# Final down-projection tile: second token half accumulated in spare PSUM banks, with the residual, square and statistic hand-offs rearranged to match

A Trainium2 kernel in raw Bass, reviewed for correctness before it was run.

## The reference

~~~python
import math
import jax, jax.numpy as jnp
from jax import lax
import numpy as np
D_MODEL = 2048
BATCH = 1
SEQ = 256
DEPTH = 1
DEC_BATCH = 8
DEC_SEQ = 4
PAST_LEN = 2048
PAGE_SIZE = 128
N_MIXERS = 4
D_MIX = D_MODEL
D_GROUP = D_MIX // N_MIXERS
N_SUB = 4
D_SUB = D_GROUP // N_SUB
N_PROJ = 8
CONV_A_W = 31
POOL_WINDOWS = (2, 4, 8, 16)
POOL_BUF = max(POOL_WINDOWS) - 1
SCONV_W = 3
CHUNK = 128
D_FF = int(math.ceil(D_MODEL * 8 / 3 / 256) * 256)
EPS = 1e-6
kernel_name = "hybrid_conv_pool_sconv_sgu_decoder_step"
def rmsnorm(x, g):
    xf = x.astype(jnp.float32)
    y = xf * lax.rsqrt(jnp.mean(xf * xf, axis=-1, keepdims=True) + EPS)
    return (y * g.astype(jnp.float32)).astype(x.dtype)
def layernorm(x, g, b):
    xf = x.astype(jnp.float32)
    mu = jnp.mean(xf, axis=-1, keepdims=True)
    var = jnp.mean(jnp.square(xf - mu), axis=-1, keepdims=True)
    y = (xf - mu) * lax.rsqrt(var + EPS)
    return (y * g.astype(jnp.float32) + b.astype(jnp.float32)).astype(x.dtype)
def causal_dwconv(buf, z, w):
    width, c = w.shape
    zp = jnp.concatenate([buf.astype(z.dtype), z], axis=1)
    y = lax.conv_general_dilated(zp, w[:, None, :].astype(z.dtype), window_strides=(1,), padding='VALID',
                                 dimension_numbers=('NWC', 'WIO', 'NWC'), feature_group_count=c)
    return y, zp[:, -(width - 1):]
def causal_multiscale_pool(buf, p, pos):
    b, l, c = p.shape
    pp = jnp.concatenate([buf.astype(p.dtype), p], axis=1)
    cs = jnp.cumsum(pp.astype(jnp.float32), axis=1)
    cs = jnp.concatenate([jnp.zeros((b, 1, c), jnp.float32), cs], axis=1)
    off = POOL_BUF + 1
    means = []
    for gi, w in enumerate(POOL_WINDOWS):
        sl = slice(gi * D_SUB, (gi + 1) * D_SUB)
        s = cs[:, off:off + l, sl] - cs[:, off - w:off - w + l, sl]
        cnt = jnp.minimum(pos + 1, w).astype(jnp.float32)[None, :, None]
        means.append(s / cnt)
    mean = jnp.concatenate(means, axis=-1)
    return (mean - p.astype(jnp.float32)).astype(p.dtype), pp[:, -POOL_BUF:]
def chunk_spatial_mix(v, w_s, b_s):
    b, l, c = v.shape
    pad = (-l) % CHUNK
    vp = jnp.pad(v, ((0, 0), (0, pad), (0, 0)))
    n = (l + pad) // CHUNK
    vr = vp.reshape(b, n, CHUNK, N_SUB, D_SUB)
    mask = jnp.tril(jnp.ones((CHUNK, CHUNK), v.dtype))
    z = jnp.einsum('gij,bnjgc->bnigc', w_s * mask[None], vr)
    z = z + jnp.transpose(b_s)[None, None, :, :, None]
    return z.reshape(b, n * CHUNK, c)[:, :l]
def mixing_sublayer(x, buf_a, buf_p, buf_c, pos, norm_mix_g, w_in, conv_a_w, conv_a_b, ln_a_g, ln_a_b,
                    pool_w, pool_scale, sconv_w, sgu_ln_g, sgu_ln_b, sgu_w, sgu_b, out_norm_g, w_out):
    b, l, _ = x.shape
    xn = rmsnorm(x, norm_mix_g)
    proj = jnp.einsum('bld,de->ble', xn, w_in)
    a_val, a_gate, p, c_h, c_b, c_c, d_u, d_v = jnp.split(proj, N_PROJ, axis=-1)
    glu = a_val * jax.nn.sigmoid(a_gate)
    ya, nbuf_a = causal_dwconv(buf_a, glu, conv_a_w)
    ya = jax.nn.silu(layernorm(ya + conv_a_b, ln_a_g, ln_a_b))
    pooled, nbuf_p = causal_multiscale_pool(buf_p, p, pos)
    yb = jnp.einsum('blgc,gcd->blgd', pooled.reshape(b, l, N_SUB, D_SUB), pool_w).reshape(b, l, D_GROUP)
    yb = yb * pool_scale
    yc_conv, nbuf_c = causal_dwconv(buf_c, c_c * c_h, sconv_w)
    yc = c_b * yc_conv
    vn = layernorm(d_v, sgu_ln_g, sgu_ln_b)
    yd = d_u * chunk_spatial_mix(vn, sgu_w, sgu_b)
    mix = jnp.stack([ya, yb, yc, yd], axis=2)
    mix = rmsnorm(mix, out_norm_g.reshape(N_MIXERS, D_GROUP)).reshape(b, l, D_MIX)
    x = x + jnp.einsum('ble,ed->bld', mix, w_out)
    return x, nbuf_a, nbuf_p, nbuf_c, vn
def ffn_sublayer(x, norm_ffn_g, w_gate, w_up, w_down):
    xn = rmsnorm(x, norm_ffn_g)
    h = jax.nn.silu(jnp.einsum('bld,df->blf', xn, w_gate)) * jnp.einsum('bld,df->blf', xn, w_up)
    return x + jnp.einsum('blf,fd->bld', h, w_down)
def setup_inputs(seed: int = 0) -> dict:
    key = jax.random.key(seed)
    ks = jax.random.split(key, 32)
    f32 = jnp.float32
    nrm = lambda k, shape, s: jax.random.normal(k, shape, f32) * s
    return {
        "x_prompt": nrm(ks[0], (BATCH, SEQ, D_MODEL), 1.0),
        "x_sample": nrm(ks[1], (DEC_BATCH, DEC_SEQ, D_MODEL), 1.0),
        "state_conv_a": nrm(ks[2], (DEPTH, DEC_BATCH, CONV_A_W - 1, D_GROUP), 0.5),
        "state_pool": nrm(ks[3], (DEPTH, DEC_BATCH, POOL_BUF, D_GROUP), 1.0),
        "state_sconv": nrm(ks[4], (DEPTH, DEC_BATCH, SCONV_W - 1, D_GROUP), 0.5),
        "norm_mix_g": 1.0 + nrm(ks[5], (DEPTH, D_MODEL), 0.05),
        "w_in": nrm(ks[6], (DEPTH, D_MODEL, N_PROJ * D_GROUP), D_MODEL ** -0.5),
        "conv_a_w": nrm(ks[7], (DEPTH, CONV_A_W, D_GROUP), CONV_A_W ** -0.5),
        "conv_a_b": nrm(ks[8], (DEPTH, D_GROUP), 0.02),
        "ln_a_g": 1.0 + nrm(ks[9], (DEPTH, D_GROUP), 0.05),
        "ln_a_b": nrm(ks[10], (DEPTH, D_GROUP), 0.02),
        "pool_w": nrm(ks[11], (DEPTH, N_SUB, D_SUB, D_SUB), D_SUB ** -0.5),
        "pool_scale": 1.0 + nrm(ks[12], (DEPTH, D_GROUP), 0.1),
        "sconv_w": nrm(ks[13], (DEPTH, SCONV_W, D_GROUP), SCONV_W ** -0.5),
        "sgu_ln_g": 1.0 + nrm(ks[14], (DEPTH, D_GROUP), 0.05),
        "sgu_ln_b": nrm(ks[15], (DEPTH, D_GROUP), 0.02),
        "sgu_w": nrm(ks[16], (DEPTH, N_SUB, CHUNK, CHUNK), CHUNK ** -0.5),
        "sgu_b": 1.0 + nrm(ks[17], (DEPTH, N_SUB, CHUNK), 0.05),
        "out_norm_g": 1.0 + nrm(ks[18], (DEPTH, D_MIX), 0.05),
        "w_out": nrm(ks[19], (DEPTH, D_MIX, D_MODEL), D_MIX ** -0.5),
        "norm_ffn_g": 1.0 + nrm(ks[20], (DEPTH, D_MODEL), 0.05),
        "w_gate": nrm(ks[21], (DEPTH, D_MODEL, D_FF), D_MODEL ** -0.5),
        "w_up": nrm(ks[22], (DEPTH, D_MODEL, D_FF), D_MODEL ** -0.5),
        "w_down": nrm(ks[23], (DEPTH, D_FF, D_MODEL), D_FF ** -0.5),
        "final_norm_g": 1.0 + nrm(ks[24], (D_MODEL,), 0.05),
    }
def reference(x_prompt, x_sample, state_conv_a, state_pool, state_sconv, norm_mix_g, w_in, conv_a_w,
              conv_a_b, ln_a_g, ln_a_b, pool_w, pool_scale, sconv_w, sgu_ln_g, sgu_ln_b, sgu_w, sgu_b,
              out_norm_g, w_out, norm_ffn_g, w_gate, w_up, w_down, final_norm_g):
    b_p, l_p, _ = x_prompt.shape
    pos_p = jnp.arange(l_p, dtype=jnp.int32)
    pos_s = PAST_LEN + jnp.arange(x_sample.shape[1], dtype=jnp.int32)
    dt = x_prompt.dtype
    zero_a = jnp.zeros((b_p, CONV_A_W - 1, D_GROUP), dt)
    zero_p = jnp.zeros((b_p, POOL_BUF, D_GROUP), dt)
    zero_c = jnp.zeros((b_p, SCONV_W - 1, D_GROUP), dt)
    hp, hs = x_prompt, x_sample
    ca_p, ca_s, pl_p, pl_s, sc_p, sc_s, v_s = [], [], [], [], [], [], []
    for l in range(DEPTH):
        params = (norm_mix_g[l], w_in[l], conv_a_w[l], conv_a_b[l], ln_a_g[l], ln_a_b[l], pool_w[l],
                  pool_scale[l], sconv_w[l], sgu_ln_g[l], sgu_ln_b[l], sgu_w[l], sgu_b[l], out_norm_g[l],
                  w_out[l])
        hp, na, npl, nc, _ = mixing_sublayer(hp, zero_a, zero_p, zero_c, pos_p, *params)
        ca_p.append(na); pl_p.append(npl); sc_p.append(nc)
        hs, na, npl, nc, vn = mixing_sublayer(hs, state_conv_a[l], state_pool[l], state_sconv[l], pos_s, *params)
        ca_s.append(na); pl_s.append(npl); sc_s.append(nc); v_s.append(vn)
        hp = ffn_sublayer(hp, norm_ffn_g[l], w_gate[l], w_up[l], w_down[l])
        hs = ffn_sublayer(hs, norm_ffn_g[l], w_gate[l], w_up[l], w_down[l])
    y_prompt = rmsnorm(hp, final_norm_g)
    y_sample = rmsnorm(hs, final_norm_g)
    return (y_prompt, y_sample, jnp.stack(ca_p), jnp.stack(ca_s), jnp.stack(pl_p), jnp.stack(pl_s),
            jnp.stack(sc_p), jnp.stack(sc_s), jnp.stack(v_s))
_drawn_inputs = setup_inputs
def setup_inputs(seed=0):
    import zlib
    import numpy as np
    out = dict(_drawn_inputs(seed))
    spreads = {}
    factors = {'conv_a_b': 3.422, 'ln_a_b': 7.105, 'sgu_ln_b': 2.856, 'sgu_b': 4.098}
    for name, (base, spread) in spreads.items():
        noise = np.random.default_rng([zlib.crc32(name.encode()), seed]).standard_normal(out[name].shape)
        drawn = base * np.exp(spread * noise) if base else spread * noise
        out[name] = __import__('jax').numpy.asarray(drawn.astype(out[name].dtype))
    for name, factor in factors.items():
        out[name] = (out[name] * factor).astype(out[name].dtype)
    return out
~~~

## The kernel before

This version failed with a data race:

~~~text
PsumBankConflict: PSUM bank conflict (core 0): DVE READ(bank0) and the earlier PE WRITE(bank0) both use PSUM bank 0, partitions 0-31, and nothing orders them: the earlier instruction is PE instruction #8690 and engine DVE is only synchronized with PE instructions through #8671. Two engines may not access one 2048-byte PSUM bank within the same 32-partition quadrant at the same time, reads included and whether or not their bytes overlap (here partitions 0-127 on PE and 0-127 on DVE): the bank is one single-ported RAM per partition and the hardware does not arbitrate. On trn2 the NEFF runs to completion and NRT reports TRAINIUM_NC_ERROR_TYPE_PSUM_COLLISION (NRT_EXEC_COMPLETED_WITH_ERR, code 1004), a colliding read can return corrupted data and a colliding Activation or DVE write is mostly dropped; measured for every pairing of a PE write, an Activation read or write and a DVE read or write in one block, clean across quadrants and across banks. Order the two with a semaphore wait, or put them on different banks. (neuron-cc's scheduler fences such pairs, in a pass concourse does not run; Tile serializes the accesses to each PSUM bank.)
Prior Instruction I-6791 :  PE Matmult out=[dt.float32@bank0_set+144:[[512, 128], [1, 144]]] in=[dt.float32r@mh_sb_set+720:[[4608, 128], [1, 144]], dt.float32r@wh_set+3072:[[4096, 128], [1, 128]]] start_tensor_calc=False stop_tensor_calc=False tile_size=(128, 128) tile_position=(0, 0) 
[cut]
~~~

Parts that the change does not touch are left out, as marked.

~~~python
from contextlib import ExitStack
import concourse.bass as bass
from concourse import mybir
from concourse.alu_op_type import AluOpType as ALU
ACT = mybir.ActivationFunctionType
F32 = mybir.dt.float32
F32R = mybir.dt.float32r
P = 128
D = 2048
KD = D // P
SEQ = 256
NB, NS = 8, 4
T = SEQ + NB * NS
GRP = 512
NG = GRP // P
F = 5632
NF = F // GRP
CW = 31
PW = 15
SW = 3
EPS = 1e-6
TK = 2
TILE = TK * GRP
RING = 4
BANKS = 6
XQ = 8
AHEAD = RING - 1
HALF_TILES, EARLY = 2, 6
GA, GS = CW - 1 + SEQ, CW - 1 + NS
PA, PS = PW + SEQ, PW + NS
CA, CS = SW - 1 + SEQ, SW - 1 + NS
GL, PL, CL = GA + NB * GS, PA + NB * PS, CA + NB * CS
A_VAL, A_GATE, POOL, C_H, C_B, C_C, D_U, D_V = range(8)
STRIPS = [A_GATE, A_VAL, POOL, D_V, D_U, C_H, C_C, C_B]
MIX_A, MIX_B, MIX_C, MIX_D = range(4)
OUT_GROUPS = [(0, (MIX_B, MIX_D)), (1, (MIX_B, MIX_D, MIX_C)), (2, (MIX_B, MIX_D, MIX_C)), (3, (MIX_B, MIX_D, MIX_C)),
              (0, (MIX_C, MIX_A)), (1, (MIX_A,)), (2, (MIX_A,)), (3, (MIX_A,))]
HALVES = GRP // (TK * P)
OUT_TILES = [(g, strip, m, half) for g, (strip, mixers) in enumerate(OUT_GROUPS) for m in mixers for half in range(HALVES)]
PER = D // (TK * P)
assert len(OUT_TILES) == (D // GRP) * PER
T_IN = 0
T_OUT = T_IN + len(STRIPS) * PER
T_G0 = T_OUT + (D // GRP) * PER
T_U0 = T_G0 + PER
T_LOOP = T_U0 + PER
PER_DN = GRP // (TK * P)
BODY = 2 * PER + (D // GRP) * PER_DN
T_END = T_LOOP + (NF - 1) * BODY
TILES = T_END + (D // GRP) * PER_DN
S_OUT = len(STRIPS)
S_G0 = S_OUT + len(OUT_GROUPS)
S_U0 = S_G0 + 1
S_LOOP = S_U0 + 1
S_BODY = 2 + D // GRP
S_END = S_LOOP + (NF - 1) * S_BODY
S_ALL = S_END + D // GRP
assert XQ == PER
assert S_BODY * NG % BANKS == 0 and BODY % RING == 0
VECS = [("conv_a_b", NG), ("ln_a_g", NG), ("ln_a_b", NG), ("pool_scale", NG),
        ("sgu_ln_g", NG), ("sgu_ln_b", NG), ("out_norm_g", KD), ("norm_ffn_g", KD), ("final_norm_g", KD),
        ("sconv_w", SW * NG), ("conv_a_w", CW * NG)]
VROW, NV = {}, 0
# ... lines 64 to 66 left out
NORM = {n: i for i, n in enumerate(["s1", "b_rms", "d_var", "d_rms", "c_rms", "a_var", "a_rms", "s2"])}
TAKEN = {n: ("var_used", i + 1) for n, i in NORM.items()}
# ... lines 69 to 72 left out
MISC = ["s1", "b0", "b1", "b2", "b3", "d_mean", "b_rms", "d_var", "vt0", "vt1", "z0", "z1", "z2", "z3",
        "d_rms", "c_rms", "a_mean", "a_var", "a_rms", "s2", "s3a", "s3b"]
STATS = ["s1", "d_mean", "b_rms", "d_var", "d_rms", "c_rms", "a_mean", "a_var", "a_rms", "s2"]
MISC_AT = {name: i for i, name in enumerate(MISC)}
STEPS = {20: 2, 21: 4, 22: 5, 25: 2, 26: 2, 27: 2, 28: 1, 29: 5, 30: 5, 31: 1, 32: 2, 33: 1, 34: 1, 35: 2, 36: 4,
# ... lines 78 to 80 left out
WARM = 9
HT = T // 2
PIECES = [(0, slice(0, 4)), (0, slice(4, 8)), (0, slice(8, 12)), (0, slice(12, 16)),
# ... lines 84 to 86 left out
GROUP_AT = {group_end(g): g for g in range(len(OUT_GROUPS))}
Y_AT = {group_end(NG + m) + 1: m for m in range(D // GRP)}
ROOT_AT = {10: "s1", 36: "b_rms", 40: "d_var", 53: "d_rms", 67: "c_rms", 77: "a_var", 84: "a_rms", T_G0 + 5: "s2"}
IN_PAIR = ("b_rms", "c_rms", "a_rms")
ACROSS = ["b_rms", "d_var", "d_rms", "c_rms", "a_mean", "a_var", "a_rms", "s2"]
LIFT_AT = {34: "b_rms", 37: "d_var", 50: "d_rms", 65: "c_rms", 70: "a_mean", 74: "a_var", 82: "a_rms", T_G0 + 2: "s2"}
def full_at(strip, n):
    return (NG - 1) * strip + n + 1
def use_of(strip, n):
    return NG * strip + n
def hybrid_step(nc, a, o):
    ctx = ExitStack()
    with ctx:
        def sb(name, cols, dt=F32):
            return ctx.enter_context(nc.sbuf_tensor(name, [P, cols], dt))
        def sem(name):
            return ctx.enter_context(nc.semaphore(name))
        def blocks(t, n=NG):
            return t.rearrange("p (n t) -> p n t", n=n)
        gx_sb = sb("x_sb", KD + KD * T)
# ... lines 107 to 111 left out
        X = blocks(x_sb, KD)
        XH, XL = blocks(xh_sb[:, :], KD), blocks(xl_sb[:, :], KD)
        MH, ML = blocks(mh_sb[:, :], KD), blocks(ml_sb[:, :], KD)
        NT = NG * T
# ... lines 116 to 122 left out
        G, PP, C = blocks(g_sb[:, :]), blocks(p_sb[:, :]), blocks(c_sb[:, :])
        SG = blocks(g_sb[:, 0:NT])
        PW_H, PW_L = (blocks(t[:, MIX_C * NT:MIX_C * NT + NG * P]) for t in (mh_sb, ml_sb))
        POOL_H, POOL_L = (t[:, MIX_A * NG:MIX_A * NG + NG, :] for t in (MH, ML))
        HU = blocks(p_sb[:, 0:NT])
        pair = sb("pair", 3 * T)
        LEV, LEV2 = blocks(t4_sq[:, 0:NG * PL]), blocks(vt_sb[:, 0:(NG - 1) * PL], NG - 1)
        B_SUM = blocks(pair[:, 0:2 * T], 2)
        WINDOWS = [t[:, 0:NB * NS * CW].rearrange("p (s r k) -> p s r k", s=NB, r=NS) for t in (t4_sq, vt_sb)]
        norm0 = sb("norm0", 3 * T)
        SETS = [[t[:, i * T:(i + 1) * T] for i in range(3)] for t in (norm0, pair)]
# ... lines 134 to 137 left out
        LOW, HIGH = slice(0, P // 2), slice(P // 2, P)
# ... lines 139 to 142 left out
        ZS, LAG = (vt_sb[:, 2 * GRP + i * NG * NB * NS:2 * GRP + (i + 1) * NG * NB * NS].rearrange("p (g s r) -> p g s r", g=NG, s=NB) for i in range(2))
# ... lines 144 to 146 left out
        CORNER = brow[:, NG * P:].rearrange("p (g e) -> p g e", g=NG)
        inv = sb("inv", NG * PW)
        scrap, eps = sb("scrap", 1), sb("eps", 1)
        WT = blocks(wt[:, :])
        PWV, BROW, INV = blocks(pw[:, :]), blocks(brow[:, 0:NG * P]), blocks(inv[:, :])
# ... lines 152 to 177 left out
        def squares_of(q):
            return (T1, T2, T4, SQ)[q // 2][:, q % 2 * TK:q % 2 * TK + TK, :]
        def last_square(b):
            return (T0, HU, SG, SQ)[b // NG][:, b % NG, :]
        GAINED = blocks(work[:, NT:4 * NT], 3 * NG)
        def gained(bs):
            return T0[:, bs.start - 3 * NG:bs.stop - 3 * NG, :] if bs.start >= 3 * NG else GAINED[:, bs, :]
        Y = x_sb.rearrange("p (h b t) -> p h b t", h=2, b=KD)
        TOKENS = [slice(h * HT, h * HT + HT) for h in range(2)]
        bank = [ctx.enter_context(nc.psum_tensor(f"bank{i}", [P, 512], F32)) for i in range(BANKS + 2)]
# ... lines 188 to 205 left out
        a_cent, a_unit, a_act, a_out = sem("a_cent"), sem("a_unit"), sem("a_act"), sem("a_out")
        squares, x_squares, halved, quartered = sem("squares"), sem("x_squares"), sem("halved"), sem("quartered")
        stat_hi, stat_lo, lifted, summed = (sem(n) for n in ("stat_hi", "stat_lo", "lifted", "summed"))
        short_done, c_scaled, sums_dve = sem("short_done"), sem("c_scaled"), sem("sums_dve")
        pw_hi, pw_lo, pooled_hi, pooled_lo = sem("pw_hi"), sem("pw_lo"), sem("pooled_hi"), sem("pooled_lo")
        scaled = [sem(f"scaled{m}") for m in range(4)]
        mix_hi, mix_lo = [sem(f"mix_hi{m}") for m in range(4)], [sem(f"mix_lo{m}") for m in range(4)]
        conv_s_prod, conv_s_sum, conv_s_bias = (sem(n) for n in ("conv_s_prod", "conv_s_sum", "conv_s_bias"))
        z_biased, x_added, x2_squares, x2_added = (sem(n) for n in ("z_biased", "x_added", "x2_squares", "x2_added"))
        ffn_silu, ffn_scaled = sem("ffn_silu"), sem("ffn_scaled")
        ffn_sig, h_hi, h_lo = sem("ffn_sig"), sem("h_hi"), sem("h_lo")
        a_stored, b_stored, v_stored, c_stored = (sem(n) for n in ("a_stored", "b_stored", "v_stored", "c_stored"))
        half_full, half_added = sem("half_full"), sem("half_added")
        last_sq, y_ready, y_stored = sem("last_sq"), sem("y_ready"), sem("y_stored")
        y_gained, s3_root, polished = sem("y_gained"), sem("s3_root"), [sem(f"polished{h}") for h in range(2)]
        SEMS = {"b_out": b_out, "vt_ready": vt_ready, "var_used": var_used, "d_cent": d_cent, "a_cent": a_cent, "z_biased": z_biased}
        def w_rows(w, row, col):
            return w[row:row + TK * P, col:col + GRP].rearrange("(k p) n -> p k n", k=TK)
        def tile_source(t):
            if t < T_OUT:
                s, kt = divmod(t, PER)
                return w_rows(a["w_in"], kt * TK * P, STRIPS[s] * GRP)
            if t < T_G0:
                _, s, m, half = OUT_TILES[t - T_OUT]
                return w_rows(a["w_out"], m * GRP + half * TK * P, s * GRP)
# ... lines 231 to 241 left out
            return w_down_rows(g, kt)[:, :, s * GRP:(s + 1) * GRP]
        def w_down_rows(g, kt):
            return a["w_down"][bass.ds(g * GRP + kt * TK * P, TK * P), :].rearrange("(k p) n -> p k n", k=TK)
        def slot(buf, t):
            return buf[:, (t % RING) * TILE:(t % RING + 1) * TILE]
        class Chain:
            def __init__(self, eng, s):
                self.eng, self.s, self.n = eng, s, 0
            def __call__(self, ins):
                self.n += 1
                ins.then_inc(self.s, 1)
                self.eng.wait_ge(self.s, self.n)
        def misc_bank(name):
            return bank[BANKS + MISC_AT[name] % 2]
        block = ctx.enter_context(nc.Block())
        def load_half(queue, t, k, landed):
            half = slot(raw, t)[:, k * GRP:(k + 1) * GRP]
            queue.dma_start(half, tile_source(t)[:, k, :]).then_inc(landed, 16)
        @block.sync
        def _(sp):
            def load(t, src, lo_count, landed_in):
                if lo_count is not None:
                    sp.wait_ge(lo_ready, lo_count)
                sp.dma_start(slot(raw, t).rearrange("p (k n) -> p k n", k=TK), src).then_inc(raw_landed[landed_in], 16)
            sp.dma_start(gx_sb[:, 0:KD + T], a["x"][:, 0:KD + T]).then_inc(x0_landed, 16)
            sp.dma_start(gx_sb[:, KD + T:KD + 2 * T], a["x"][:, KD + T:KD + 2 * T]).then_inc(x_landed[0], 16)
            for t in range(1, T_LOOP):
                if t < XQ:
# ... lines 270 to 298 left out
        def _(pool):
# ... lines 300 to 320 left out
            V = T0[:, :, SEQ:T].rearrange("p g (s r) -> p g s r", s=NB)
# ... lines 322 to 330 left out
            pool.tensor_tensor(T2[:, :, SEQ:T].rearrange("p g (s r) -> p g s r", s=NB), ZS,
                               BROW[:, :, 0:NS].unsqueeze(2).to_broadcast([P, NG, NB, NS]), ALU.add).then_inc(zs_ready, 1)
            for b in range(1, KD - NG):
                pool.wait_ge(last_sq, b + 1)
                ins = pool.tensor_tensor(sum_sq, last_square(0) if b == 1 else sum_sq, last_square(b), ALU.add)
                if b == KD - NG - 1:
# ... lines 337 to 340 left out
        def _(act):
# ... lines 342 to 353 left out
            def square(src, ready, count, prior=None):
                act.wait_ge(ready, count)
                if prior is not None:
                    act.wait_ge(stat_lo, STATS.index(prior) + 1)
                act.activation(SQ, src, ACT.Square).then_inc(squares, 1)
            def root(name):
                _, r, t = SETS[name in IN_PAIR]
                act.wait_ge(misc_full, MISC_AT[name] + 1)
                act.activation(r, misc_bank(name)[:, 0:T], ACT.Abs_reciprocal_sqrt, bias=eps[:, :]).then_inc(root_made, 1)
                act.wait_ge(root_made, NORM[name] + 1)
                act.activation(t, r, ACT.Square, scale=0.5 ** 0.5).then_inc(root_ready, 1)
            def lift(name):
                act.wait_ge(quartered, STATS.index(name) + 1)
# ... lines 367 to 381 left out
            def hi_half(t, k):
                act.wait_ge(*((first_landed[t], 16) if k == 0 else (raw_landed[t], 16)))
                half = slice(k * GRP, (k + 1) * GRP)
                act.activation(slot(wh, t)[:, half], slot(raw, t)[:, half], ACT.Copy).then_inc(first_hi if k == 0 else hi_ready, 1)
            def hi_first_half():
                act.wait_ge(first_landed[0], 16)
                for cols, made in ((slice(0, GRP // 2), leading_hi), (slice(GRP // 2, GRP), first_hi)):
                    act.activation(slot(wh, 0)[:, cols], slot(raw, 0)[:, cols], ACT.Copy).then_inc(made, 1)
            act.wait_ge(const_ready, 1)
            table(ACT.Copy)
# ... lines 392 to 403 left out
            for t in range(T_LOOP):
# ... lines 405 to 408 left out
                for q in range(min(2 * t, t + AHEAD), min(2 * t + 2, t + AHEAD + 1, XQ)):
                    act.activation(squares_of(q), X[:, q * TK:q * TK + TK, :], ACT.Square).then_inc(x_squares, 1)
                if t == 4:
                    hi_at(t + AHEAD)
# ... lines 413 to 416 left out
                if t == PER - 1:
                    for n in range(NG):
                        if n < NG - 1:
                            act.wait_ge(banks_full, full_at(0, n))
                        else:
                            act.wait_ge(tile_used, PER)
                        act.activation(T0[:, n, :], bank[use_of(0, n) % BANKS][:, 0:T], ACT.Copy).then_inc(banks_free, 1)
                if t == 11:
                    act.wait_ge(gate_scaled, 1)
# ... lines 426 to 435 left out
                if t == 17:
                    act.wait_ge(banks_free, use_of(1, NG - 1) + 1)
                    act.wait_ge(hist_landed, 64)
                    act.dma_start(o["a"], G[:, :, SEQ:]).then_inc(a_stored, 16)
# ... lines 440 to 448 left out
                if t == 24:
                    act.wait_ge(banks_free, use_of(2, NG - 1) + 1)
                    act.dma_start(o["p"], PP[:, :, SEQ:]).then_inc(b_stored, 16)
                if 30 <= t <= 31:
# ... lines 453 to 478 left out
                if t == 56:
                    act.wait_ge(banks_free, use_of(6, NG - 1) + 1)
                    act.dma_start(o["c"], C[:, :, SEQ:]).then_inc(c_stored, 16)
                    for b in range(NG):
# ... lines 483 to 504 left out
                if t in Y_AT:
                    for b in range(Y_AT[t] * NG, Y_AT[t] * NG + NG):
                        act.wait_ge(banks_free, use_of(S_OUT + NG + b // NG, b % NG) + 1)
                        act.activation(XH[:, b, :], X[:, b, :], ACT.Copy, scale=v("norm_ffn_g", b)).then_inc(y_hi, 1)
                    if Y_AT[t] == NG - 1:
                        act.wait_ge(mix_lo[MIX_A], HALVES)
                    act.activation((T2, T4, SQ, T1)[Y_AT[t]], X[:, Y_AT[t] * NG:Y_AT[t] * NG + NG, :],
                                   ACT.Square).then_inc(x2_squares, 1)
                if t == T_U0:
                    for b in range(NG):
                        act.wait_ge(banks_free, use_of(S_G0, b) + 1)
                        act.activation(T0[:, b, :], SG[:, b, :], ACT.Sigmoid).then_inc(ffn_sig, 1)
                if t in LIFT_AT:
                    lift(LIFT_AT[t])
            def hidden_hi(count):
                for b in range(NG):
                    act.wait_ge(banks_free, count + b + 1)
                    act.activation(MH[:, b, :], HU[:, b, :], ACT.Copy).then_inc(h_hi, 1)
            hidden_hi(use_of(S_U0, 0))
            with act.Fori(0, NF - 1) as g:
                for j in range(BODY):
                    t = T_LOOP + j + AHEAD
                    hi(t, g * (16 * BODY // RING) + 16 * (t // RING + 1), g * BODY + (t - RING + 1))
                    if j == PER:
                        for b in range(NG):
                            act.wait_ge(banks_free, g * (S_BODY * NG) + (use_of(S_LOOP, b) + 1))
                            act.activation(T0[:, b, :], SG[:, b, :], ACT.Sigmoid).then_inc(ffn_sig, 1)
                    if j == BODY - 1:
                        hidden_hi(g * (S_BODY * NG) + use_of(S_LOOP + S_BODY - 1, 0))
            def last_squares(bs):
                for b in bs:
                    act.wait_ge(banks_free, use_of(S_END, b) + 1)
                    act.activation(last_square(b), X[:, b, :], ACT.Square).then_inc(last_sq, 1)
            def gain(m):
                for b in range(m * NG, m * NG + NG):
                    act.activation(gained(slice(b, b + 1))[:, 0, :], X[:, b, :], ACT.Copy, scale=v("final_norm_g", b)).then_inc(y_gained, 1)
            table(ACT.Abs_reciprocal_sqrt)
            for t in range(T_END, TILES):
                hi_at(t + AHEAD)
                if t > T_END and (t - T_END) % PER_DN == 0:
                    m = (t - T_END) // PER_DN - 1
                    last_squares(range(m * NG, m * NG + NG))
                    gain(m)
            def half_square(h, n):
                act.wait_ge(half_added, h * NG + n + 1)
                act.activation(last_square(KD - NG + n)[:, TOKENS[h]], X[:, KD - NG + n, TOKENS[h]], ACT.Square).then_inc(last_sq, 1)
            def half_gain(h):
                for b in range(KD - NG, KD):
                    act.activation(gained(slice(b, b + 1))[:, 0, TOKENS[h]], X[:, b, TOKENS[h]], ACT.Copy,
                                   scale=v("final_norm_g", b)).then_inc(y_gained, 1)
            def last_rsqrt(h):
                name = ("s3a", "s3b")[h]
                act.wait_ge(misc_full, MISC_AT[name] + 1)
                act.activation(SETS[0][1][:, TOKENS[h]], misc_bank(name)[:, TOKENS[h]], ACT.Abs_reciprocal_sqrt,
                               bias=eps[:, :]).then_inc(s3_root, 1)
            for n in range(NG):
                half_square(0, n)
            half_square(1, 0)
            act.wait_ge(sums, 1)
            last_rsqrt(0)
            half_square(1, 1)
            half_square(1, 2)
            half_gain(0)
            half_square(1, 3)
            last_rsqrt(1)
            act.wait_ge(s3_root, 2)
            act.activation(SETS[0][2][:, TOKENS[1]], SETS[0][1][:, TOKENS[1]], ACT.Square, scale=0.5 ** 0.5).then_inc(polished[1], 1)
            half_gain(1)
        @block.vector
        def _(dve):
            chain = Chain(dve, dve_chain)
            steps_done = [NG]
            def lo(t, count):
                dve.wait_ge(hi_ready, count)
                dve.tensor_tensor(slot(wl, t), slot(raw, t), slot(wh, t).bitcast(F32), ALU.subtract).then_inc(lo_ready, 1)
            def lo_at(t):
# ... lines 581 to 597 left out
            def lo_half(t, k):
                dve.wait_ge(*((first_hi, t + 1) if k == 0 else (hi_ready, t + 1)))
                half = slice(k * GRP, (k + 1) * GRP)
                dve.tensor_tensor(slot(wl, t)[:, half], slot(raw, t)[:, half], slot(wh, t)[:, half].bitcast(F32),
                                  ALU.subtract).then_inc(first_lo if k == 0 else lo_ready, 1)
            def inv_root(name, dst, k_set=0):
                _, r, t = SETS[k_set]
                k = NORM[name]
# ... lines 606 to 609 left out
                chain(dve.scalar_tensor_tensor(out=dst, in0=t, scalar=1.5, in1=r, op0=ALU.add, op1=ALU.mult))
            def fold(dst, src, i):
                dve.tensor_tensor(dst[:, 0:2, :], src[:, 0:2, :], src[:, 2:4, :], ALU.add).then_inc(halved, 1)
                dve.wait_ge(halved, i)
                dve.tensor_tensor(dst[:, 0, :], dst[:, 0, :], dst[:, 1, :], ALU.add).then_inc(quartered, 1)
                dve.wait_ge(quartered, i)
                if STATS[i - 1] not in ACROSS:
                    if i > 1:
                        dve.wait_ge(misc_full, MISC_AT[STATS[i - 2]] + 1)
                    dve.tensor_copy(stat_h[:, :], dst[:, 0, :]).then_inc(stat_hi, 1)
                    dve.wait_ge(stat_hi, i)
                    dve.tensor_tensor(stat_l[:, :], dst[:, 0, :], stat_h[:, :].bitcast(F32), ALU.subtract).then_inc(stat_lo, 1)
            def fold_across(dst, i):
                name = STATS[i - 1]
                total = dst[LOW, 0, :]
                dve.wait_ge(lifted, ACROSS.index(name) + 1)
                dve.tensor_tensor(total, total, lifted_sum[LOW, :], ALU.add).then_inc(summed, 1)
                dve.wait_ge(misc_full, MISC_AT[STATS[i - 2]] + 1)
                dve.wait_ge(summed, ACROSS.index(name) + 1)
# ... lines 629 to 635 left out
            def mixer_lo(m, y):
                for h in range(HALVES):
                    bs, ms = slice(h * TK, h * TK + TK), slice(m * NG + h * TK, m * NG + h * TK + TK)
                    dve.wait_ge(mix_hi[m], h + 1)
                    dve.tensor_tensor(ML[:, ms, :], y[:, bs, :], MH[:, ms, :].bitcast(F32), ALU.subtract).then_inc(mix_lo[m], 1)
            def conv_steps(n):
                for i in range(steps_done[0], steps_done[0] + n):
# ... lines 643 to 645 left out
                    dve.scalar_tensor_tensor(out=acc, in0=src, scalar=tap(k, b), in1=acc, op0=ALU.mult,
                                             op1=ALU.add).then_inc(conv_done, 1)
                steps_done[0] += n
            def sample_products(b):
# ... lines 650 to 652 left out
            def sample_sum(b):
                ys = T1[:, b, SEQ:].rearrange("p (s r) -> p s r", s=NB)
                dve.wait_ge(conv_s_prod, b + 1)
                dve.tensor_reduce(out=ys, in_=WINDOWS[b % 2], axis=mybir.AxisListType.X, op=ALU.add).then_inc(conv_s_sum, 1)
            def short_tap(k):
                for b in range(NG):
# ... lines 659 to 662 left out
                    ins.then_inc(short_done, 1)
            def pool_sums(dst, src, width):
                start = 2 * width - 1
                dve.tensor_tensor(dst[:, :, start:PL], src[:, :, start:PL], src[:, :, start - width:PL - width],
                                  ALU.add).then_inc(pool_level, 1)
            def pool_heads():
                for buf, first in ((LEV, 0), (LEV2, 1)):
# ... lines 670 to 680 left out
            def residual(b, src):
                dve.tensor_tensor(X[:, b, :], src[:, 0:T], X[:, b, :], ALU.add).then_inc(banks_free, 1)
            def hidden(n, src):
                dve.tensor_tensor(HU[:, n, :], src[:, 0:T], SG[:, n, :], ALU.mult).then_inc(banks_free, 1)
            def hidden_lo(b, count):
                dve.wait_ge(h_hi, count)
                dve.tensor_tensor(ML[:, b, :], HU[:, b, :], MH[:, b, :].bitcast(F32), ALU.subtract).then_inc(h_lo, 1)
            def silu(count):
                for n in range(NG):
# ... lines 690 to 705 left out
            for t in range(T_LOOP):
                if t + AHEAD < XQ:
                    x_part(t + AHEAD)
                if t == 15:
                    dve.wait_ge(hist_landed, 64)
                    dve.wait_ge(gate_ready, 1)
                    for n in range(NG):
                        src, dst, sig = two(in_block(1, n)[:, 0:T]), g_at(n, CW - 1), two(T0[:, n, :])
                        dve.tensor_tensor(dst[0], src[0], sig[0], ALU.mult).then_inc(glu_ready, 1)
                        dve.tensor_tensor(dst[1], src[1], sig[1], ALU.mult).then_inc(banks_free, 1)
                if t == 23:
# ... lines 717 to 824 left out
                if t == 34:
                    dve.wait_ge(misc_full, MISC_AT["d_mean"] + 1)
                    dve.tensor_tensor(T0, T0, over_blocks(misc_bank("d_mean")[:, 0:T]), ALU.add).then_inc(d_cent, 1)
                if t == 36:
                    inv_root("b_rms", SETS[1][0], 1)
# ... lines 830 to 842 left out
                if t in (46, 48):
                    bs = slice(t - 46, t - 44)
                    dve.wait_ge(mats_landed, 32)
                    for n in range(bs.start, bs.stop):
                        dve.wait_ge(misc_full, MISC_AT[f"z{n}"] + 1)
                        src, dst = (z.rearrange("p (c i) -> p c i", c=2) for z in (misc_bank(f"z{n}")[:, 0:SEQ], T2[:, n, 0:SEQ]))
                        dve.tensor_tensor(dst, src, BROW[:, n, :].unsqueeze(1).to_broadcast([P, 2, P]), ALU.add).then_inc(z_biased, 1)
                    dve.wait_ge(banks_free, use_of(4, bs.stop - 1) + 1)
                    dve.wait_ge(z_biased, bs.stop)
                    dve.wait_ge(zs_ready, 1)
# ... lines 853 to 864 left out
                if t == 56:
                    dve.wait_ge(banks_free, use_of(6, NG - 1) + 1)
                if 57 <= t <= 58:
                    short_tap(t - 56)
# ... lines 869 to 909 left out
                if t == T_G0 + 1:
                    dve.wait_ge(x2_squares, 2)
                    dve.tensor_tensor(T2, T2, T4, ALU.add).then_inc(x2_added, 1)
                    dve.wait_ge(x2_squares, 4)
                    dve.tensor_tensor(SQ, SQ, T1, ALU.add).then_inc(x2_added, 1)
                if t == T_G0 + 2:
                    dve.wait_ge(x2_added, 2)
                    dve.tensor_tensor(SQ, SQ, T2, ALU.add).then_inc(x2_added, 1)
                    dve.wait_ge(x2_added, 3)
                    fold(SQ, SQ, 10)
# ... lines 920 to 922 left out
                if t == T_U0 - 1:
                    for n in range(NG):
                        src = strip_block(S_G0, n, t)
                        dve.tensor_tensor(SG[:, n, :], src[:, 0:T], s_bc[:, :], ALU.mult).then_inc(banks_free, 1)
                if t == T_U0 + 1:
                    silu(0)
# ... lines 929 to 935 left out
            with dve.Fori(0, NF - 1) as g:
# ... lines 937 to 942 left out
                for j in range(BODY):
# ... lines 944 to 946 left out
                    if j == PER - 1:
                        for n in range(NG):
                            src = loop_block(0, n, j)
                            dve.tensor_tensor(SG[:, n, :], src[:, 0:T], s_bc[:, :], ALU.mult).then_inc(banks_free, 1)
                    if PER < j < BODY - PER and j % PER_DN == PER_DN - 1:
                        s = (j - PER) // PER_DN
# ... lines 953 to 960 left out
                            if n % TK == TK - 1:
                                for m in range(n - TK + 1, n + 1):
                                    hidden_lo(m, g * NG + (NG + m + 1))
                        lo(t, g * BODY + (t + 1))
            for t in range(T_END, TILES - 1):
                lo_at(t + AHEAD)
                if (t - T_END) % PER_DN == PER_DN - 1:
                    s = (t - T_END) // PER_DN
                    for n in range(NG):
                        residual(s * NG + n, strip_block(S_END + s, n, t))
            def half_residual(h, n):
                src, ts = bank[use_of(S_END + D // GRP - 1, n) % BANKS], TOKENS[h]
                dve.wait_ge(half_full, h * NG + n + 1)
                dve.tensor_tensor(X[:, KD - NG + n, ts], src[:, ts], X[:, KD - NG + n, ts], ALU.add).then_inc(half_added, 1)
            def half_sum(h, i):
                ts = TOKENS[h]
                dve.wait_ge(last_sq, KD - NG + h * NG + i + 1)
                if i:
                    dve.wait_ge(sums_dve, 2 * h + 1)
                dve.tensor_tensor(one_sq[:, ts], (one_sq if i else sum_sq)[:, ts], SQ[:, i, ts], ALU.add).then_inc(sums_dve, 1)
            half_residual(0, 0)
            half_residual(0, 1)
            dve.wait_ge(sums, 1)
            half_sum(0, 0)
            half_residual(0, 2)
            half_sum(0, 1)
# ... lines 987 to 991 left out
            def times_var(h):
                dve.wait_ge(polished[h], 1)
                t = SETS[0][2][:, TOKENS[h]]
                dve.scalar_tensor_tensor(out=t, in0=misc_bank(("s3a", "s3b")[h])[:, TOKENS[h]], scalar=-EPS, in1=t,
                                         op0=ALU.add, op1=ALU.mult).then_inc(polished[h], 1)
            def last_root(h):
                dve.wait_ge(polished[h], 2)
                r, t = (SETS[0][i][:, TOKENS[h]] for i in (1, 2))
                dve.scalar_tensor_tensor(out=s_bc[:, TOKENS[h]], in0=t, scalar=1.5, in1=r, op0=ALU.add,
                                         op1=ALU.mult).then_inc(polished[h], 1)
            def piece(i):
                h, bs = PIECES[i]
                n = bs.stop - bs.start
                dve.wait_ge(polished[h], 3)
                dve.wait_ge(y_gained, KD + NG if h and bs.stop > KD - NG else KD if h else bs.stop)
                dve.scalar_tensor_tensor(out=Y[:, h, bs, :], in0=gained(bs)[:, :, TOKENS[h]], scalar=1.0,
                                         in1=s_bc[:, TOKENS[h]].unsqueeze(1).to_broadcast([P, n, HT]),
                                         op0=ALU.mult, op1=ALU.mult).then_inc(y_ready, 1)
            half_residual(1, 0)
            halved_square()
            times_var(0)
            last_root(0)
            piece(0)
            half_residual(1, 1)
            half_sum(1, 0)
            half_residual(1, 2)
            half_sum(1, 1)
            piece(1)
            half_residual(1, 3)
            piece(2)
            times_var(1)
            piece(3)
            last_root(1)
            for i in range(4, len(PIECES)):
                piece(i)
        @block.tensor
        def _(pe):
            def into(name):
                i = MISC_AT[name]
                if i >= 2:
                    s, count = TAKEN[MISC[i - 2]]
                    pe.wait_ge(SEMS[s], count)
                return misc_bank(name)
            def mean_of(name, weights=mean_g):
                M = into(name)
# ... lines 1037 to 1039 left out
                else:
                    pe.matmul(M[:, 0:T], weights[:, :], stat_h[:, :], start=True, stop=False)
                    pe.matmul(M[:, 0:T], weights[:, :], stat_l[:, :], start=False, stop=True).then_inc(misc_full, 1)
            def turn(name, parts):
                for out, in_ in parts:
                    last = pe.transpose(out, in_, ident[:, :])
                last.then_inc(misc_full, 1)
            def products(t, banks, moving, first, last, free_count, moving_ready=None):
                W_H, W_L = (slot(x, t).rearrange("p (k n) -> p k n", k=TK) for x in (wh, wl))
                if moving_ready is not None:
                    pe.wait_ge(*moving_ready)
                for n in range(NG):
                    if first and not (isinstance(free_count, int) and free_count + n <= 0):
                        pe.wait_ge(banks_free, free_count + n)
                    for k in range(TK):
                        hi_, lo_ = moving(k)
# ... lines 1056 to 1059 left out
                    if last and n < NG - 1:
                        mm.then_inc(banks_full, 1)
                mm.then_inc(tile_used, 1)
            def strip_banks(strip):
                return [bank[use_of(strip, n) % BANKS] for n in range(NG)]
# ... lines 1065 to 1071 left out
            def by_kind(t, ks, hi_made, lo_made):
                W_H, W_L = (slot(x, t).rearrange("p (k n) -> p k n", k=TK) for x in (wh, wl))
# ... lines 1074 to 1098 left out
            for t in range(EARLY, T_LOOP):
# ... lines 1100 to 1112 left out
                if 29 <= t <= 30:
                    for b in (0, 1) if t == 29 else (2, 3):
                        M = into(f"b{b}")
# ... lines 1116 to 1119 left out
                        pe.matmul(M[:, 0:T], PW_H[:, b, :], POOL_L[:, b, :], start=False, stop=False)
                        pe.matmul(M[:, 0:T], PW_L[:, b, :], POOL_H[:, b, :], start=False, stop=True).then_inc(misc_full, 1)
                if t == 33:
                    mean_of("d_mean")
# ... lines 1124 to 1127 left out
                if t == 43:
                    pe.wait_ge(vn_ready, NG)
                    for c in range(2):
                        M = into(f"vt{c}")
                        turn(f"vt{c}", [(M[:, b * P:(b + 1) * P], T0[:, b, c * P:(c + 1) * P]) for b in range(NG)])
                if t in (45, 47):
                    pe.wait_ge(vt_ready, 2)
                    pe.wait_ge(masked, 1)
                    for b in (0, 1) if t == 45 else (2, 3):
                        M, cols = into(f"z{b}"), slice(b * P, (b + 1) * P)
                        for c in range(2):
                            mm = pe.matmul(M[:, c * P:(c + 1) * P], vt[:, c, cols], WT[:, b, :], start=True, stop=True)
                        mm.then_inc(misc_full, 1)
                if t == 52:
                    mean_of("d_rms")
# ... lines 1143 to 1162 left out
                    pe.wait_ge(lo_ready, g * BODY + (t + 1))
                    products(t, strip_banks(S_LOOP + i), lambda k: (xh[:, base + k, :], xl[:, base + k, :]), kt == 0,
                             kt == tiles - 1, g * (NG * S_BODY) + (use_of(S_LOOP + i, 0) - BANKS + 1),
                             (h_lo, g * NG + NG) if j == PER else None)
            for t in range(T_END, TILES - 1):
                s, kt = divmod(t - T_END, PER_DN)
                tile(t, S_END + s, kt, PER_DN, MH, ML, kt * TK, (h_lo, (NF - 1) * NG + kt * TK + TK) if s == 0 else None)
            t = TILES - 1
            banks = strip_banks(S_END + D // GRP - 1)
            W_H, W_L = (slot(x, t).rearrange("p (k n) -> p k n", k=TK) for x in (wh, wl))
            def half_block(n, k, h):
                cols, m, ts = slice(n * P, (n + 1) * P), NG - TK + k, TOKENS[h]
                pe.matmul(banks[n][:, ts], W_H[:, k, cols], MH[:, m, ts], start=False, stop=False)
                pe.matmul(banks[n][:, ts], W_H[:, k, cols], ML[:, m, ts], start=False, stop=False)
                mm = pe.matmul(banks[n][:, ts], W_L[:, k, cols], MH[:, m, ts], start=False, stop=k == TK - 1)
                if k == TK - 1:
                    mm.then_inc(half_full, 1)
            S3 = [misc_bank(name) for name in ("s3a", "s3b")]
            def last_sums(h):
                ts = TOKENS[h]
                pe.wait_ge(sums_dve, 2 * h + 2)
                pe.matmul(S3[h][:, ts], ones_d[:, :], one_sq[:, ts], start=True, stop=False)
                pe.wait_ge(last_sq, KD - NG + h * NG + NG - 1)
                pe.matmul(S3[h][:, ts], ones_d[:, :], SQ[:, NG - 2, ts], start=False, stop=False)
            def last_statistic(h):
                ts = TOKENS[h]
                pe.wait_ge(last_sq, KD - NG + h * NG + NG)
                pe.matmul(S3[h][:, ts], ones_d[:, :], SQ[:, NG - 1, ts], start=False, stop=True).then_inc(misc_full, 1)
            into("s3a")
            into("s3b")
            pe.wait_ge(lo_ready, t + 1)
            for n in range(NG):
                for k in range(TK):
                    half_block(n, k, 0)
            half_block(0, 0, 1)
            last_sums(0)
            half_block(0, 1, 1)
            last_statistic(0)
            for n in range(1, NG):
                for k in range(TK):
                    half_block(n, k, 1)
            last_sums(1)
            last_statistic(1)
def kernel(**inputs):
# ... lines 1207 to 1234 left out
    for name, x in host.items():
        x = np.ascontiguousarray(x)
        arrays[f"in_{name}"] = x
        ins[name] = nc.dram_tensor(f"in_{name}", x.shape, mybir.dt.from_np(x.dtype), kind="ExternalInput").ap()
    outs = {n: nc.dram_tensor(f"out_{n}", s, F32, kind="ExternalOutput").ap() for n, s in shapes.items()}
# ... lines 1240 to 1252 left out
~~~

## The change

The last tile of the last down-projection strip is computed in two token halves so that the final norm of the first half overlaps the matmuls of the second. The change moves the second half's remaining products into the two PSUM banks the last strip leaves idle, so the four strip banks receive no PE write once their first half is finished. DVE adds the older partial sum from the strip banks and then the rest from the spare banks, two blocks per instruction. ACT squares those blocks in pairs, and the semaphore counts follow the new grouping.

~~~diff
--- before.py
+++ after.py
@@ -214,9 +214,9 @@
         z_biased, x_added, x2_squares, x2_added = (sem(n) for n in ("z_biased", "x_added", "x2_squares", "x2_added"))
         ffn_silu, ffn_scaled = sem("ffn_silu"), sem("ffn_scaled")
         ffn_sig, h_hi, h_lo = sem("ffn_sig"), sem("h_hi"), sem("h_lo")
         a_stored, b_stored, v_stored, c_stored = (sem(n) for n in ("a_stored", "b_stored", "v_stored", "c_stored"))
-        half_full, half_added = sem("half_full"), sem("half_added")
+        half_full, half_added, rest_added = sem("half_full"), sem("half_added"), sem("rest_added")
         last_sq, y_ready, y_stored = sem("last_sq"), sem("y_ready"), sem("y_stored")
         y_gained, s3_root, polished = sem("y_gained"), sem("s3_root"), [sem(f"polished{h}") for h in range(2)]
         SEMS = {"b_out": b_out, "vt_ready": vt_ready, "var_used": var_used, "d_cent": d_cent, "a_cent": a_cent, "z_biased": z_biased}
         def w_rows(w, row, col):
@@ -250,8 +250,10 @@
             def __call__(self, ins):
                 self.n += 1
                 ins.then_inc(self.s, 1)
                 self.eng.wait_ge(self.s, self.n)
+        def rest_bank(i):
+            return bank[use_of(S_END + D // GRP, i) % BANKS]
         def misc_bank(name):
             return bank[BANKS + MISC_AT[name] % 2]
         block = ctx.enter_context(nc.Block())
         def load_half(queue, t, k, landed):
@@ -544,11 +546,16 @@
                 if t > T_END and (t - T_END) % PER_DN == 0:
                     m = (t - T_END) // PER_DN - 1
                     last_squares(range(m * NG, m * NG + NG))
                     gain(m)
-            def half_square(h, n):
-                act.wait_ge(half_added, h * NG + n + 1)
-                act.activation(last_square(KD - NG + n)[:, TOKENS[h]], X[:, KD - NG + n, TOKENS[h]], ACT.Square).then_inc(last_sq, 1)
+            def half_square(n):
+                act.wait_ge(half_added, n + 1)
+                act.activation(SQ[:, n, TOKENS[0]], X[:, KD - NG + n, TOKENS[0]], ACT.Square).then_inc(last_sq, 1)
+            def rest_squares(i):
+                ns = slice(i * TK, i * TK + TK)
+                act.wait_ge(half_added, NG + i + 1)
+                act.activation(SQ[:, ns, TOKENS[1]], X[:, KD - NG + i * TK:KD - NG + i * TK + TK, TOKENS[1]],
+                               ACT.Square).then_inc(last_sq, TK)
             def half_gain(h):
                 for b in range(KD - NG, KD):
                     act.activation(gained(slice(b, b + 1))[:, 0, TOKENS[h]], X[:, b, TOKENS[h]], ACT.Copy,
                                    scale=v("final_norm_g", b)).then_inc(y_gained, 1)
@@ -557,16 +564,14 @@
                 act.wait_ge(misc_full, MISC_AT[name] + 1)
                 act.activation(SETS[0][1][:, TOKENS[h]], misc_bank(name)[:, TOKENS[h]], ACT.Abs_reciprocal_sqrt,
                                bias=eps[:, :]).then_inc(s3_root, 1)
             for n in range(NG):
-                half_square(0, n)
-            half_square(1, 0)
+                half_square(n)
             act.wait_ge(sums, 1)
             last_rsqrt(0)
-            half_square(1, 1)
-            half_square(1, 2)
             half_gain(0)
-            half_square(1, 3)
+            rest_squares(0)
+            rest_squares(1)
             last_rsqrt(1)
             act.wait_ge(s3_root, 2)
             act.activation(SETS[0][2][:, TOKENS[1]], SETS[0][1][:, TOKENS[1]], ACT.Square, scale=0.5 ** 0.5).then_inc(polished[1], 1)
             half_gain(1)
@@ -969,10 +974,15 @@
                     for n in range(NG):
                         residual(s * NG + n, strip_block(S_END + s, n, t))
             def half_residual(h, n):
                 src, ts = bank[use_of(S_END + D // GRP - 1, n) % BANKS], TOKENS[h]
-                dve.wait_ge(half_full, h * NG + n + 1)
-                dve.tensor_tensor(X[:, KD - NG + n, ts], src[:, ts], X[:, KD - NG + n, ts], ALU.add).then_inc(half_added, 1)
+                dve.wait_ge(half_full, n + 1)
+                dve.tensor_tensor(X[:, KD - NG + n, ts], src[:, ts], X[:, KD - NG + n, ts], ALU.add).then_inc(rest_added if h else half_added, 1)
+            def rest_residual(i):
+                dst = X[:, KD - NG + i * TK:KD - NG + i * TK + TK, TOKENS[1]]
+                dve.wait_ge(rest_added, i * TK + TK)
+                dve.wait_ge(half_full, NG + i + 1)
+                dve.tensor_tensor(dst, blocks(rest_bank(i)[:, 0:T], TK), dst, ALU.add).then_inc(half_added, 1)
             def half_sum(h, i):
                 ts = TOKENS[h]
                 dve.wait_ge(last_sq, KD - NG + h * NG + i + 1)
                 if i:
@@ -1006,19 +1016,19 @@
                 dve.wait_ge(y_gained, KD + NG if h and bs.stop > KD - NG else KD if h else bs.stop)
                 dve.scalar_tensor_tensor(out=Y[:, h, bs, :], in0=gained(bs)[:, :, TOKENS[h]], scalar=1.0,
                                          in1=s_bc[:, TOKENS[h]].unsqueeze(1).to_broadcast([P, n, HT]),
                                          op0=ALU.mult, op1=ALU.mult).then_inc(y_ready, 1)
-            half_residual(1, 0)
+            for n in range(NG):
+                half_residual(1, n)
             halved_square()
             times_var(0)
             last_root(0)
             piece(0)
-            half_residual(1, 1)
+            rest_residual(0)
+            piece(1)
             half_sum(1, 0)
-            half_residual(1, 2)
             half_sum(1, 1)
-            piece(1)
-            half_residual(1, 3)
+            rest_residual(1)
             piece(2)
             times_var(1)
             piece(3)
             last_root(1)
@@ -1171,12 +1181,13 @@
             banks = strip_banks(S_END + D // GRP - 1)
             W_H, W_L = (slot(x, t).rearrange("p (k n) -> p k n", k=TK) for x in (wh, wl))
             def half_block(n, k, h):
                 cols, m, ts = slice(n * P, (n + 1) * P), NG - TK + k, TOKENS[h]
-                pe.matmul(banks[n][:, ts], W_H[:, k, cols], MH[:, m, ts], start=False, stop=False)
-                pe.matmul(banks[n][:, ts], W_H[:, k, cols], ML[:, m, ts], start=False, stop=False)
-                mm = pe.matmul(banks[n][:, ts], W_L[:, k, cols], MH[:, m, ts], start=False, stop=k == TK - 1)
-                if k == TK - 1:
+                out = rest_bank(n // TK)[:, n % TK * HT:n % TK * HT + HT] if h else banks[n][:, ts]
+                pe.matmul(out, W_H[:, k, cols], MH[:, m, ts], start=h == 1 and k == 0, stop=False)
+                pe.matmul(out, W_H[:, k, cols], ML[:, m, ts], start=False, stop=False)
+                mm = pe.matmul(out, W_L[:, k, cols], MH[:, m, ts], start=False, stop=k == TK - 1)
+                if k == TK - 1 and (h == 0 or n % TK == TK - 1):
                     mm.then_inc(half_full, 1)
             S3 = [misc_bank(name) for name in ("s3a", "s3b")]
             def last_sums(h):
                 ts = TOKENS[h]
@@ -1189,8 +1200,9 @@
                 pe.wait_ge(last_sq, KD - NG + h * NG + NG)
                 pe.matmul(S3[h][:, ts], ones_d[:, :], SQ[:, NG - 1, ts], start=False, stop=True).then_inc(misc_full, 1)
             into("s3a")
             into("s3b")
+            pe.wait_ge(banks_free, use_of(S_END + D // GRP - 2, NG - 1) + 1)
             pe.wait_ge(lo_ready, t + 1)
             for n in range(NG):
                 for k in range(TK):
                     half_block(n, k, 0)
~~~

## The check

The check is the build for the chip, then a run in the instruction-level simulator with its race detector on. The run must end, and the outputs must be finite and agree with the reference within bounds. The ways it can end:

A. it passes
B. a data race: two accesses to the same memory (SBUF, PSUM or DRAM) that nothing orders, a PSUM bank conflict among them
C. a semaphore race: a wait that different increments can meet, or an increment or clear that is not ordered with a wait and can change what the wait sees
D. deadlock or hang: instructions wait on each other for ever, whether the build finds the cycle, the simulator stops, or the run times out
E. NaN or inf turns up in an output or on the way
F. wrong values: finite, but they differ from the reference by more than the check allows
G. a read of memory that was never written or still holds another tile's data, or an access out of bounds
H. the build refuses the kernel: no space, an operand or instruction that the hardware rules do not allow, or a check of the builder such as low-precision accumulation
I. the chip stops the program with an error

## The review, before the run

**Bank numbers.** `S_END` = 18 + 10·6 = 78, so the last strip is 81. Its uses 324..327 fall on banks 0..3. `rest_bank(i)` is use 328 + i, which is bank 4 or 5. `misc_bank` stays on 6 and 7, with s3a on 6 and s3b on 7. The sets are disjoint.

**The reported conflict.** With `h == 0`, PE writes `banks[n][:, ts]` and increments `half_full` on the last matmul for n. With `h == 1`, it writes only `rest_bank(n // TK)`. The last PE write to bank n is therefore the one that brings `half_full` to n + 1. Both `half_residual(0, n)` and `half_residual(1, n)` wait for n + 1. No later PE write touches banks 0..3.

**Reuse of banks 4 and 5.** Strip 80 used them last (uses 322, 323). The new `pe.wait_ge(banks_free, use_of(S_END + D // GRP - 2, NG - 1) + 1)` waits for 324, the count after DVE's last residual of that strip. DVE reaches it at tile `T_END + 5` without needing any PE work on the final tile, so there is no cycle.

**Accumulation flags.** In bank 4, n = 0 occupies columns 0..143 and n = 1 occupies 144..287. `start` on n = 1 clears written-bits over the whole bank, as the Trainium skill's "PSUM — Partial Sum Buffer" page states. By then n = 0 has run both k values and stopped, and its data survives. The `z` matmuls already issue two starts in one bank before a single read. Bank 5 is the same.

**`half_full`.** Four increments come from half 0, then one each at n = 1 and n = 3. `rest_residual(i)` waits for 5 and 6, and each covers both blocks in its bank.

**`half_added` and `rest_added`.** `half_added` gets 1..4 from half 0 and 5, 6 from `rest_residual`. ACT waits for n + 1 and then NG + i + 1. `rest_added` reaches 4, and the waits for 2 and 4 fence the same-engine read-after-write on X.

**`last_sq`.** The count is 12, then 16, then 18 and 20 through `then_inc(last_sq, TK)`. DVE waits for 17 and 18, PE for 19 and 20. All are met by the pair that produces the data, and all increments come from ACT. An increment of 2 on a compute instruction is unusual, and the visible code shows no precedent.

**Deadlock trace.**
- DVE's second-half strip adds need only `half_full` up to 4.
- `halved_square` comes after `last_rsqrt(0)`, which needs `last_statistic(0)`, which needs `last_sq` 16 and `sums_dve` 2. Both are produced earlier.
- ACT then runs `half_gain(0)` and waits for `rest_residual(0)`. DVE reaches that after `piece(0)`, which, beyond DVE's own `polished[0]` steps, needs only `y_gained` 4.
- `half_sum(1, 0)` and `half_sum(1, 1)` need `rest_squares(0)`. `rest_residual(1)` and `rest_squares(1)` follow, then `last_sums(1)`. No cycle appears.

**SBUF overlap.** `rest_residual(0)` writes `X[:, 12:14, TOKENS[1]]` while ACT may still read `X[:, 13, TOKENS[0]]` in `half_gain(0)`. The bytes are disjoint, although the strided span encloses that read. `half_gain(0)` overwrites T0 only after `act.wait_ge(sums, 1)`. `rest_squares` writes only second-half columns of SQ.

**Y over X.** Y aliases `x_sb`: first-half pieces cover X blocks 0..7 and second-half pieces blocks 8..15. A second-half piece of blocks 8..11 would overwrite X 12..13 with only a wait for `KD`, before `half_gain(1)` finishes. The second-half entries of `PIECES` are not shown. That wait is unchanged.

**Values and shapes.** The second half of X receives the first down tile from `bank[n]` and the second from the spare bank, with `m = NG - TK + k`. `blocks(rest_bank(i)[:, 0:T], TK)` is [128, 2, 144], equal to `dst`. Only one operand is in PSUM.

**Open group.** Columns 144..287 of banks 0..3 never receive a matmul with `stop=True` before DVE reads them. The PSUM page says the hardware allows a synchronised read in the middle of a group and that the last-matmul flag has no observable effect. A stricter check in the tools is the remaining risk.

**Least trusted place:** that read, followed by `then_inc(last_sq, TK)` and the hidden pieces.

Chances: A 76%, B 8%, C 2%, D 2%, E 1%, F 3%, G 3%, H 4%, I 1%.

Forecast: A.

## The result

The version failed with a data race.

~~~text
RaceCondition: Single-core race (core 0)
WRITE(x_sb) without proper synchronization with prior op READ(x_sb) which is Activation instruction #626, but this WRITE is only synchronized with Activation instructions through #625.
Prior Instruction I-1434 : ACT Activation out=[dt.float32@work_set+144:[[5760, 128], [1, 144]]] in=[dt.float32@x_sb_set+3616:[[4624, 128], [1, 144]], 0, dt.float32@vec_set+68:[[208, 128], [1, 1]], 0] func=ActivationFunctionType.Copy  update:S[y_gained]++1
Current Instruction I-2806 : DVE TensorScalarPtr wait:S[y_gained]>=16 out=[dt.float32@x_sb_set+3472:[[4624, 128], [1, 576]]] in=[dt.float32@work_set+3600:[[5760, 128], [288, 4], [1, 144]], 1, dt.float32@s_bc_set+144:[[288, 128], [0, 4], [1, 144]]] op0=AluOpType.mult reverse0=False op1=AluOpType.mult reverse1=False apply_transpose=False is_tensor_scalar_addr=False is_scalar_tensor_tensor=True is_tensor_tensor_scan=False negate_second_output=False  update:S[y_ready]++1
~~~

## The repair

A later version passed the same check. Against the failing version:

~~~diff
--- before.py
+++ after.py
@@ -1007,19 +1007,19 @@
             def last_root(h):
                 dve.wait_ge(polished[h], 2)
                 r, t = (SETS[0][i][:, TOKENS[h]] for i in (1, 2))
                 dve.scalar_tensor_tensor(out=s_bc[:, TOKENS[h]], in0=t, scalar=1.5, in1=r, op0=ALU.add,
                                          op1=ALU.mult).then_inc(polished[h], 1)
             def piece(i):
                 h, bs = PIECES[i]
                 n = bs.stop - bs.start
                 dve.wait_ge(polished[h], 3)
-                dve.wait_ge(y_gained, KD + NG if h and bs.stop > KD - NG else KD if h else bs.stop)
+                dve.wait_ge(y_gained, KD + NG if h and bs.stop > KD // 2 else KD if h else bs.stop)
                 dve.scalar_tensor_tensor(out=Y[:, h, bs, :], in0=gained(bs)[:, :, TOKENS[h]], scalar=1.0,
                                          in1=s_bc[:, TOKENS[h]].unsqueeze(1).to_broadcast([P, n, HT]),
                                          op0=ALU.mult, op1=ALU.mult).then_inc(y_ready, 1)
             for n in range(NG):
                 half_residual(1, n)
             halved_square()
             times_var(0)
             last_root(0)
             piece(0)
~~~

## Why

**The two instructions.** The offsets in the message identify them. The `x_sb` row is 4624 wide, which is `KD + KD * T` = 16 + 16·288, so 16 gain columns come before X.

The prior read starts at 3616 − 16 = 3600 = 12·288 + 144 and is 144 long. That is `X[:, 12, TOKENS[1]]`. Its output is `work_set+144`, the second half of `T0[:, 0, :]`, and it increments `y_gained`. It is the first activation of `half_gain(1)`.

The current write starts at 3472 − 16 = 3456 and is 576 long. Y stores half 1 from column 16·144 = 2304, and 3456 − 2304 = 8·144. The write is therefore `Y[:, 1, 8:12, :]`, from `piece` with h = 1 and blocks 8 to 11. In X these columns are 3456..4031, which is the whole of X blocks 12 and 13.

**The missing order.** `half_gain(1)` reads the second half of X blocks 12..15 and must be done with 12 and 13 before this write. The guard is `dve.wait_ge(y_gained, KD + NG if h and bs.stop > KD - NG else KD if h else bs.stop)`. For this piece `bs.stop` is 12 and `KD - NG` is 12. The test 12 > 12 is false, so the wait is for `KD` = 16, which the message prints as `S[y_gained]>=16`.

`y_gained` gets 12 increments from `gain(0)`, `gain(1)` and `gain(2)`, 4 from `half_gain(0)` and 4 from `half_gain(1)`. A count of 16 is complete before `half_gain(1)` starts.

The other wait in `piece`, `polished[h]` at 3, rests on one ACT increment. That is the Square into `SETS[0][2][:, TOKENS[1]]`, written directly before `half_gain(1)`. DVE is therefore known to follow that Square and nothing after it. The message's pair, #625 synchronized and #626 not, fits this.

**The mistake in the threshold.** It tests which gained blocks the piece reads and not which X blocks it overwrites. Reading gained blocks 8..11 needs only the earlier counts. Half-1 piece `bs` overwrites X blocks 8 + `bs.start`/2 up to 8 + `bs.stop`/2. It enters X 12..15 as soon as `bs.stop` exceeds 8.

**Relation to the change.** The diff touches neither this wait nor the order of the Square and `half_gain(1)`. By reading, the hazard was already there. The earlier run stopped on the PSUM conflict and does not show it. The new run no longer reports that conflict.

**The repair.** One line changes: `bs.stop > KD - NG` becomes `bs.stop > KD // 2`. Since 12 > 8, the piece waits for 20, the total count, so all of `half_gain(1)` has been read. Pieces ending at 8 or lower write only X 8..11, and 16 covers those. Counted in whole X blocks, the bound is `KD - 2 * NG` = 8, which equals `KD // 2` for these sizes.

This is a cure, since it orders the reported read and write with a count that, in the printed code, only ACT raises. It adds no cycle, because `half_gain(1)` contains no wait and directly follows the Square that the piece already depends on. Nothing else differs in the version that passed, so the spare banks, the second-half reads of banks 0..3 and `then_inc(last_sq, TK)` stayed as they were.

**Not settled.** The evidence does not show whether the detector would have reported this race in the version before, had the bank conflict been absent. It also does not show how much time the longer wait costs.

## On a chip

The fault could do harm on a chip: if DVE reached the write first, ACT would read finished outputs in place of residual values for X blocks 12 and 13, giving wrong second-half results in those blocks. The Trainium skill's page "Trainium Architecture — The Big Picture" says that engines run in parallel and that unsynchronized access to the same memory is a real hazard. How often DVE would get there first is not shown by any run.

## The review in hindsight

The review described this fault and then set it aside. It wrote: "A second-half piece of blocks 8..11 would overwrite X 12..13 with only a wait for `KD`, before `half_gain(1)` finishes." It closed with "That wait is unchanged" and gave B only 8%.

The assumption this suggests, left unchecked, was that an unchanged line had already been proved. The version before had failed on a bank conflict in the same closing phase, so its run vouched for nothing that executes later.

The review also did not count `y_gained` as 12 + 4 + 4, nor ask what `polished[1]` orders. Both are in printed code. They show that no other printed wait puts `half_gain(1)` ahead of a half-1 piece with `bs.stop` from 9 to 12, unless a piece with a larger stop, which waits for 20, runs before it.

Whether such a piece exists depends on entries of `PIECES` that are left out, so certainty was not available. The visible half-0 pieces are four blocks wide, and one more of that width at 8..12 is exactly the unsafe case.

The suspicions it ranked highest, the read of columns that no `stop=True` matmul wrote and the increment of 2, are both still in the version that passed.

## What to carry to other kernels

When an output is written over its input in another layout, derive each wait from the input blocks the write covers as well as from the blocks it reads; here the two thresholds were 8 and 12. Count the semaphore over all its producers and check that the awaited value cannot be reached before every reader of the overwritten bytes has finished. When the previous run stopped at a fault, treat unchanged lines that execute after it as unproved.
